# A change to a kernel

A Trainium2 kernel in Tile for eight cores. Each change is traced through the code before it is run; then its result is given, and at the end why.

## The inputs

From the reference program:

~~~python
D_MODEL = 1024
BATCH = 1
SEQ = 1024
DEPTH = 2
CHUNK = 64
Q_BLOCK = 128
HEAD_DIM = 64
N_FOX_HEADS = D_MODEL // HEAD_DIM
FOX_WIDTH = N_FOX_HEADS * HEAD_DIM
N_DIFF_HEADS = D_MODEL // (2 * HEAD_DIM)
DIFF_QK_WIDTH = N_DIFF_HEADS * HEAD_DIM
DIFF_V_DIM = 2 * HEAD_DIM
DIFF_WIDTH = N_DIFF_HEADS * DIFF_V_DIM
N_A_LAYERS = DEPTH // 2
N_B_LAYERS = DEPTH - N_A_LAYERS
NUM_BUCKETS = 32
MAX_DISTANCE = 128
RMS_EPS = 1e-6
NEG_INF = -1e30
kernel_name = "yoco_fox_diffattn_hybrid"
_drawn_inputs = setup_float32
def setup_float32(seed: int = 0) -> dict:
    key = jax.random.key(0)
    ks = jax.random.split(key, 24)
    f32 = jnp.float32
    D = D_MODEL
    a_in_cols = 4 * FOX_WIDTH + N_FOX_HEADS
    b_in_cols = 2 * DIFF_QK_WIDTH + DIFF_WIDTH
    kv_cols = 2 * DIFF_QK_WIDTH + DIFF_WIDTH
    def nrm(k, shape, scale):
        return jax.random.normal(k, shape, f32) * scale
    def gain(k, shape):
        return 1.0 + 0.05 * jax.random.normal(k, shape, f32)
    return {
        "x": jax.random.normal(ks[0], (BATCH, SEQ, D), f32),
        "a_norm": gain(ks[1], (N_A_LAYERS, D)),
        "a_w_in": nrm(ks[2], (N_A_LAYERS, D, a_in_cols), D ** -0.5),
        "a_b_f": jax.random.uniform(ks[3], (N_A_LAYERS, N_FOX_HEADS), f32, 1.0, 4.0),
        "a_q_norm": gain(ks[4], (N_A_LAYERS, HEAD_DIM)),
        "a_k_norm": gain(ks[5], (N_A_LAYERS, HEAD_DIM)),
        "a_w_out": nrm(ks[6], (N_A_LAYERS, FOX_WIDTH, D), FOX_WIDTH ** -0.5),
        "kv_norm": gain(ks[7], (D,)),
        "kv_w": nrm(ks[8], (D, kv_cols), D ** -0.5),
        "kv_k_norm": gain(ks[9], (2, HEAD_DIM)),
        "rel_bias": nrm(ks[10], (NUM_BUCKETS, 2, N_DIFF_HEADS), 0.5),
        "b_norm": gain(ks[11], (N_B_LAYERS, D)),
        "b_w_in": nrm(ks[12], (N_B_LAYERS, D, b_in_cols), D ** -0.5),
        "b_q_norm": gain(ks[13], (N_B_LAYERS, 2, HEAD_DIM)),
        "b_lam_q1": nrm(ks[14], (N_B_LAYERS, HEAD_DIM), 0.1),
        "b_lam_k1": nrm(ks[15], (N_B_LAYERS, HEAD_DIM), 0.1),
        "b_lam_q2": nrm(ks[16], (N_B_LAYERS, HEAD_DIM), 0.1),
        "b_lam_k2": nrm(ks[17], (N_B_LAYERS, HEAD_DIM), 0.1),
        "b_sub_norm": gain(ks[18], (N_B_LAYERS, DIFF_V_DIM)),
        "b_w_out": nrm(ks[19], (N_B_LAYERS, DIFF_WIDTH, D), DIFF_WIDTH ** -0.5),
    }
def setup_float32(seed=0):
    import zlib
    import numpy as np
    out = dict(_drawn_inputs(seed))
    spreads = {}
    factors = {'a_q_norm': 6.064,
     'a_k_norm': 5.214,
     'kv_k_norm': 2.72,
     'b_q_norm': 3.099,
     'b_lam_q1': 8.0,
     'b_sub_norm': 3.406}
    for name, (base, spread) in spreads.items():
        noise = np.random.default_rng([zlib.crc32(name.encode()), seed]).standard_normal(out[name].shape)
        drawn = base * np.exp(spread * noise) if base else spread * noise
        out[name] = __import__('jax').numpy.asarray(drawn.astype(out[name].dtype))
    for name, factor in factors.items():
        out[name] = (out[name] * factor).astype(out[name].dtype)
    return out
def setup_inputs():
    return {k: jnp.asarray(v).astype(jnp.bfloat16) for k, v in setup_float32(0).items()}
~~~

## The kernel

This version passes the check below.

~~~python
import math
import numpy as np
import ml_dtypes
import concourse.bass as bass
from concourse import mybir
AF = mybir.ActivationFunctionType
ALU = mybir.AluOpType
AX = mybir.AxisListType
F32 = mybir.dt.float32
F16 = mybir.dt.float16
BF = mybir.dt.bfloat16
S = 1024
D = 1024
NCH = 8
NH = 2
EPS = 1e-6
NEG = -1e30
MSC = 64.0
LAMBDA_INIT = 0.8 - 0.6 * math.exp(-0.3)
def input_shard_spec():
    return {"rel_bias": (None, None, ("core_a", "core_b", "hbm"))}
def _bucket(rel):
    n = abs(rel)
    b = 16 if rel > 0 else 0
    if n < 8:
        return b + n
    for v, lo in ((15, 91), (14, 64), (13, 46), (12, 32), (11, 23), (10, 16), (9, 12), (8, 8)):
        if n >= lo:
            return b + v
def _consts():
    p = np.arange(128)
    ident = np.eye(128, dtype=np.float32)
    m1 = np.where(p[None, :] > p[:, None], NEG, 0.0)
    ones = np.ones((128, 128))
    blk = np.kron(np.eye(2), np.ones((64, 64)))
    aug = np.zeros((128, 4))
    for h in range(2):
        aug[64 + 2 * h:66 + 2 * h, h] = MSC
        aug[96 + h, 2 + h] = MSC
    cb = np.concatenate([ident, m1, ones, blk, m1.T, aug], 1).astype(ml_dtypes.bfloat16)
    tri = (p[:, None] <= p[None, :]).astype(np.float32)
    cf = np.concatenate([tri, ones], 1).astype(np.float32)
    oh = np.zeros((32, 768), np.float32)
    for j in range(384):
        oh[_bucket(j - 255), j] += 1
        oh[_bucket(127 - j), 384 + j] += 1
    oh[15] -= 1.0
    return cb, cf, oh.astype(ml_dtypes.bfloat16)
class _Task:
    __slots__ = ("eng", "dur", "fn", "deps", "acq", "rel", "lat", "prio", "start", "end", "users", "idx", "left", "tail", "alt")
    def __init__(self, eng, dur, fn, deps, acq, rel, lat):
        self.eng, self.dur, self.fn, self.lat = eng, dur, fn, lat
        self.deps = [d for d in deps if d is not None]
        self.acq, self.rel = acq, rel
        self.users = []
        self.start = self.end = None
        self.alt = None
class _Plan:
    SLOTS = {"s": 4, "po": 2, "m": 2, "sq": 2, "f": 2, "gt": 2, "e": 2, "P": 6, "ctx": 3, "un": 2}
    TICK = 3413.0
    HOPS = {"PE": 200, "ACT": 175, "DVE": 155}
    PREFER = {}
    def __init__(self):
        self.tasks = []
        self.bonus = 0
    def hop(self, a, b):
        return 0 if a == b else self.HOPS.get(a, 100)
    def add(self, eng, dur, fn, deps=(), acq=(), rel=(), lat=0, alt=None):
        t = _Task(eng, dur, fn, deps, acq, rel, lat)
        t.alt = alt
        t.idx = len(self.tasks)
        kind = ".".join(w for w in fn.__qualname__.split(".")[2:] if w[0] not in "<d")
        t.prio = self.bonus + self.PREFER.get(kind, 0)
        self.tasks.append(t)
        return t
    def run(self):
        for t in self.tasks:
            for d in t.deps:
                d.users.append(t)
        for t in reversed(self.tasks):
            t.tail = t.dur + t.lat + max((u.tail + self.hop(t.eng, u.eng) for u in t.users), default=0)
            t.prio += t.tail
        for t in self.tasks:
            t.left = len(t.deps)
        free = {}
        cols = {}
        held = {k: [] for k in self.SLOTS}
        holder = {}
        ready = [t for t in self.tasks if t.left == 0]
        order = []
        while ready:
            cand = []
            for t in ready:
                opts = [(t.eng, t.dur, t.fn)] + list(t.alt or ())
                best = None
                for o in opts:
                    est = free.get(o[0], 0)
                    for d in t.deps:
                        est = max(est, d.end + d.lat + self.hop(d.eng, o[0]))
                    for a in t.acq:
                        h = held[a]
                        n = self.SLOTS[a]
                        if len(h) >= n:
                            r = h[len(h) - n]
                            est = max(est, float("inf") if r[0] is None else r[0] + 165)
                    if best is None or est + o[1] < best[0] + best[1][1]:
                        best = (est, o)
                cand.append((best[0], t, best[1]))
            lo = min(c[0] for c in cand)
            assert lo < float("inf"), "no task can run"
            first = min((c for c in cand if c[0] == lo), key=lambda c: -c[1].prio)
            est, t, opt = max((c for c in cand if c[2][0] == first[2][0] and c[0] <= lo + 60), key=lambda c: c[1].prio)
            t.eng, t.dur, t.fn = opt
            if t.eng == "PE":
                k = int(est // self.TICK)
                if k and cols.get(k - 1, 0) < 3060:
                    t.dur *= 1.6
                x = est
                while x < est + t.dur:
                    k = int(x // self.TICK)
                    y = min(est + t.dur, (k + 1) * self.TICK)
                    cols[k] = cols.get(k, 0) + (y - x) / t.dur * opt[1] / 0.52
                    x = y
            t.start, t.end = est, est + t.dur
            free[t.eng] = t.end
            for a in t.acq:
                slot = [None]
                held[a].append(slot)
                holder[t.idx, a] = slot
            for owner, a in t.rel:
                holder[owner.idx, a][0] = t.end
            ready.remove(t)
            order.append(t)
            for u in t.users:
                u.left -= 1
                if u.left == 0:
                    ready.append(u)
        assert len(order) == len(self.tasks)
        order.sort(key=lambda t: t.start)
        return order
def kernel(tc, ins, outs):
    nc = tc.nc
    out = outs[0]
    G = [list(range(8))]
    cb_np, cf_np, oh_np = _consts()
    cb_d = nc.inline_tensor(cb_np, name="cb")
    cf_d = nc.inline_tensor(cf_np, name="cf")
    oh_d = nc.inline_tensor(oh_np, name="oh")
    nc.scalar.preload_act_table_set("natural_log_exp_and_others")
    pid = nc.sync.partition_id()
    from contextlib import ExitStack
    with ExitStack() as es:
        cp = es.enter_context(tc.sbuf_pool(name="cp", bufs=1))
        wk = es.enter_context(tc.sbuf_pool(name="wk", bufs=2))
        pp = es.enter_context(tc.sbuf_pool(name="pp", bufs=6))
        wk3 = es.enter_context(tc.sbuf_pool(name="wk3", bufs=3))
        psS = es.enter_context(tc.psum_pool(name="psS", bufs=4))
        psO = es.enter_context(tc.psum_pool(name="psO", bufs=2))
        psM = es.enter_context(tc.psum_pool(name="psM", bufs=2))
        dp = es.enter_context(tc.tile_pool(name="dp", bufs=1, space=bass.MemoryType.DRAM))
        def mm(o, l, r, start=True, stop=True):
            nc.tensor.matmul(o, l, r, start=start, stop=stop)
        es.enter_context(tc.manual_schedule())
        U = {}
        own = {}
        for L in "AB":
            for j in range(2):
                U[L, j] = cp.tile([128, NCH, 8, 64], F16, name=f"U{L}{j}")
                own[L, j] = cp.tile([128, NCH, 64], F16, name=f"own{L}{j}")
        recv = {}
        for L in "AB":
            for j in range(2):
                recv[L, j] = cp.tile([128, 8, 64], F16, name=f"recv{L}{j}")
        fin = [cp.tile([64, 8, D], BF, name=f"fin{j}") for j in range(2)]
        shared = [t[:] for t in U.values()] + [t[:] for t in recv.values()] + [t[:] for t in fin]
        cc = es.enter_context(tc.collective(replica_groups=G, shared_outs=shared, sems=16))
        semi = iter(range(16))
        gra = cp.tile([8, 128], BF, name="gra")
        nc.scalar.dma_start(out=gra[:], in_=ins["a_norm"][0].rearrange("(c p) -> c p", p=128))
        cbt = cp.tile([128, 644], BF, name="cbt")
        nc.scalar.dma_start(out=cbt[:], in_=cb_d[:, :])
        grow = cp.tile([21, 128], BF, name="grow")
        for r, src in ((16, ins["a_q_norm"]), (17, ins["a_k_norm"])):
            nc.gpsimd.dma_start(out=grow[r:r + 1, :].rearrange("o (t d) -> o t d", t=2), in_=src[:, :].unsqueeze(1).broadcast_to([1, 2, 64]))
        nc.gpsimd.dma_start(out=grow[18:19, :], in_=ins["b_q_norm"][0].rearrange("t d -> (t d)").unsqueeze(0))
        nc.gpsimd.dma_start(out=grow[19:20, :], in_=ins["kv_k_norm"][:, :].rearrange("t d -> (t d)").unsqueeze(0))
        nc.gpsimd.dma_start(out=grow[20:21, :], in_=ins["b_sub_norm"][:, :])
        for r0, src in ((0, ins["b_norm"][0]), (8, ins["kv_norm"])):
            nc.gpsimd.dma_start(out=grow[r0:r0 + 8, :], in_=src.rearrange("(c p) -> c p", p=128))
        xo = cp.tile([128, D], BF, name="xo")
        xr = ins["x"][0].rearrange("(j r p) d -> j r p d", j=2, p=64)
        for j in range(2):
            nc.sync.dma_start(out=xo[j * 64:(j + 1) * 64, :], in_=xr[j, bass.ds(pid, 1), :, :].rearrange("o p d -> (o p) d"))
        cft = cp.tile([128, 256], F32, name="cft")
        trif, onesf = cft[:, 0:128], cft[:, 128:256]
        idb = cbt[:, 0:128]
        onesb, blkb = cbt[:, 256:384], cbt[:, 384:512]
        wA = cp.tile([128, NCH, 514], BF, name="wA")
        awr = ins["a_w_in"][0].rearrange("(c p) e -> p c e", p=128)
        for dst, g in ((256, 1), (0, 0), (384, 2)):
            nc.sync.dma_start(out=wA[:, :, dst:dst + 128], in_=awr[:, :, bass.ds(pid * 128 + g * 1024, 128)])
        bfb = cp.tile([128, 2], BF, name="bfb")
        nc.sync.dma_start(out=bfb[:], in_=ins["a_b_f"][0:1, bass.ds(pid * 2, 2)].broadcast_to([128, 2]))
        epst = cp.tile([128, 1], F32, name="epst")
        nc.vector.memset(epst[:], EPS)
        onet = cp.tile([128, 1], F32, name="onet")
        nc.vector.memset(onet[:], 1.0)
        id16 = cp.tile([128, 128], F16, name="id16t")
        qa, ka, va = {}, {}, {}
        for L in "AB":
            qa[L] = cp.tile([128, 2, S], F16, name=f"qa{L}")
            ka[L] = cp.tile([128, 2, S], F16, name=f"ka{L}")
        va["A"] = cp.tile([128, 8, 2, 65], F16, name="vaA")
        va["B"] = cp.tile([128, 8, 129], F16, name="vaB")
        sg = {L: cp.tile([128, S], F16, name=f"sg{L}") for L in "AB"}
        pre = cp.tile([128, 8, 2], F32, name="pre")
        nc.vector.memset(pre[:], 0.0)
        dz = cp.tile([128, 512], F16, name="dz")
        nc.vector.memset(dz[:], 0.0)
        nc.vector.memset(va["A"][:, :, :, 64:65], 1.0)
        nc.vector.memset(va["B"][:, :, 128:129], 1.0)
        nc.vector.memset(qa["A"][64:128, :, :], 0.0)
        nc.vector.memset(ka["A"][64:128, :, :], 0.0)
        def rsqrt(dst, src, scale, tmp):
            nc.scalar.activation(tmp, src, AF.Ln, bias=epst[0:src.shape[0], :], scale=scale)
            nc.scalar.activation(dst, tmp, AF.Exp, scale=-0.5)
        ssx = cp.tile([128, 1], F32, name="ssx")
        dg = cp.tile([128, 128], F16, name="dg")
        sqx = wk.tile([128, D], BF, name="sqx", tag="gt")
        nc.scalar.activation(sqx[:], xo[:], AF.Square, accum_out=ssx[:])
        rx = cp.tile([128, 2], F32, name="rx")
        rsqrt(rx[:, 0:1], ssx[:], 1.0 / D, rx[:, 1:2])
        nc.vector.tensor_copy(id16[:], idb)
        augf = cp.tile([128, 4], F32, name="augf")
        nc.vector.tensor_copy(augf[:], cbt[:, 640:644])
        gaf = cp.tile([128, 8], F32, name="gaf")
        pw = psM.tile([128, 512], F32, name="pw", tag="m")
        for k in range(12):
            mm(pw[:], dz[:, 0:128], dz[:])
        pga = psM.tile([128, 8], BF, name="pga", tag="m")
        nc.tensor.transpose(pga[:], gra[:], idb[0:8, 0:8])
        nc.vector.tensor_copy(gaf[:], pga[:])
        nc.vector.tensor_scalar(dg[:], id16[:], rx[:, 0:1], None, op0=ALU.mult)
        def bcast(dst, src, **pat):
            s = cc.sems[next(semi)]
            n = cc.remote_dma_broadcast_einops(dst, src, remote_sem=s, **pat)
            return lambda: cc.wait_inc(s, n, acquire=[dst])
        def allgather(L, j, k):
            cs = slice(4 * k, 4 * k + 4)
            return bcast(U[L, j][:, cs, :, :], own[L, j][:, cs, :], repeat="R p k c -> S p k R c")
        pts = [psS.tile([128, 4, 128], F32, name="pt", tag="s") for k in range(2)]
        for c in range(NCH):
            mm(pts[c // 4][:, c % 4, :], xo[:, c * 128:(c + 1) * 128], dg[:])
        waits = []
        for j in range(2):
            for k in range(2):
                cs = slice(4 * k, 4 * k + 4)
                nc.vector.tensor_tensor(own["A", j][:, cs, :], pts[k][:, :, j * 64:(j + 1) * 64], gaf[:, cs].unsqueeze(2).broadcast_to([128, 4, 64]), op=ALU.mult)
                waits.append(allgather("A", j, k))
            if j == 0:
                nc.vector.tensor_copy(wA[0:1, 0, 512:513], own["A", 0][0:1, 7, 0:1])
                nc.vector.tensor_copy(cft[0:1, 0:1], own["A", 0][0:1, 7, 0:1])
                nc.sync.dma_start(out=wA[:, :, 512:514], in_=awr[:, :, bass.ds(pid * 2 + 4096, 2)])
                nc.sync.dma_start(out=cft[:], in_=cf_d[:, :])
        nc.vector.tensor_copy(wA[0:1, 0, 128:129], own["A", 1][0:1, 7, 0:1])
        nc.sync.dma_start(out=wA[:, :, 128:256], in_=awr[:, :, bass.ds(pid * 128 + 3 * 1024, 128)])
        xT = cp.tile([128, NCH, 128], BF, name="xT")
        pt = psS.tile([128, NCH, 128], BF, name="ptx", tag="s")
        for c in range(NCH):
            nc.tensor.transpose(pt[:, c, :], xo[:, c * 128:(c + 1) * 128], idb)
        nc.scalar.copy(xT[:], pt[:])
        gf = cp.tile([128, 21], F32, name="gf")
        for k in range(6):
            mm(pw[:], dz[:, 0:128], dz[:])
        pg = psM.tile([128, 21], BF, name="pg", tag="m")
        nc.tensor.transpose(pg[:], grow[:], idb[0:21, 0:21])
        nc.vector.tensor_copy(gf[:], pg[:])
        for col, v in ((16, 0.125), (18, 0.125), (20, 1.0 - LAMBDA_INIT)):
            nc.vector.tensor_scalar(gf[:, col:col + 1], gf[:, col:col + 1], v, None, op0=ALU.mult)
        for k in range(2):
            mm(pw[:], dz[:, 0:128], dz[:])
        for wait in waits:
            wait()
        u0 = U["A", 0]
        wo = {"A": cp.tile([128, NCH, D], BF, name="woA"), "B": cp.tile([128, NCH, D], BF, name="woB")}
        wB = cp.tile([128, NCH, 512], F16, name="wB")
        wBr = wB[:].bitcast(BF)
        bwr = ins["b_w_in"][0].rearrange("(c p) e -> p c e", p=128)
        kvr = ins["kv_w"].rearrange("(c p) e -> p c e", p=128)
        oht = cp.tile([32, 768], BF, name="oht")
        relb = cp.tile([32, 2], BF, name="relb")
        lamv = cp.tile([128, 4, 64], BF, name="lamv")
        nc.sync.dma_start(out=oht[:], in_=oh_d[:, :])
        nc.sync.dma_start(out=relb[:], in_=ins["rel_bias"][:, :, 0])
        for k, nm in enumerate(("b_lam_q1", "b_lam_k1", "b_lam_q2", "b_lam_k2")):
            nc.sync.dma_start(out=lamv[:, k, :], in_=ins[nm][0:1, :].broadcast_to([128, 64]))
        nc.vector.tensor_copy(wo["A"][0:1, 0, 0:1], u0[0:1, 0, 0, 0:1])
        nc.vector.tensor_copy(wBr[0:1, 0, 0:512:64], u0[0:1, 0, 0, 0:8])
        nc.sync.dma_start(out=wo["A"][:], in_=ins["a_w_out"][0].rearrange("(c p) e -> p c e", p=128))
        nc.sync.dma_start(out=wBr[:, :, 256:320], in_=kvr[:, :, bass.ds(pid * 64, 64)])
        nc.sync.dma_start(out=wBr[:, :, 320:384], in_=kvr[:, :, bass.ds(pid * 64 + 512, 64)])
        nc.sync.dma_start(out=wBr[:, :, 0:64], in_=bwr[:, :, bass.ds(pid * 64, 64)])
        nc.sync.dma_start(out=wBr[:, :, 64:128], in_=bwr[:, :, bass.ds(pid * 64 + 512, 64)])
        nc.sync.dma_start(out=wBr[:, :, 384:512], in_=kvr[:, :, bass.ds(pid * 128 + 1024, 128)])
        nc.sync.dma_start(out=wBr[:, :, 128:256], in_=bwr[:, :, bass.ds(pid * 128 + 1024, 128)])
        nc.sync.dma_start(out=wo["B"][:], in_=ins["b_w_out"][0].rearrange("(c p) e -> p c e", p=128))
        plan = _Plan()
        PE, ACT, DVE, POOL, SP = "PE", "ACT", "DVE", "POOL", "SP"
        def T(eng, dur, fn, deps=(), acq=(), rel=(), lat=0, alt=None):
            return plan.add(eng, dur, fn, deps, acq, rel, lat, alt)
        def at(t):
            return plan.add("-%d" % len(plan.tasks), 0, lambda: None, lat=t)
        def cols(*ns):
            return sum(max(64, n) for n in ns) * 0.52
        def cA(n, sb=False):
            return (93 if sb else 52) + n * 0.833
        def cD(n):
            return 65 + n * 1.042
        arrive = {("A", 0): [at(0), at(1450)], ("A", 1): [at(3050), at(4700)]}
        loaded = {"wF": at(3250), "cft": at(5100), "gate": at(6550), "woA": at(13500), "small": at(8500), "wB": at(19500), "woB": at(26000)}
        augA = []
        for h in range(2):
            augA.append(T(DVE, 396, lambda h=h: nc.vector.tensor_scalar(qa["A"][64:96, h, :], qa["A"][64:96, h, :], augf[64:96, 0 + h:1 + h], None, op0=ALU.add)))
            augA.append(T(DVE, 396, lambda h=h: nc.vector.tensor_scalar(ka["A"][96:128, h, :], ka["A"][96:128, h, :], augf[96:128, 2 + h:3 + h], None, op0=ALU.add)))
        mW = cp.tile([128, 512], BF, name="mW")
        maskA = T(DVE, 250, lambda: nc.vector.memset(mW[:, 0:384], 0.0))
        maskA = T(DVE, 100, lambda: nc.vector.tensor_copy(mW[:, 384:512], cbt[:, 128:256]), [maskA])
        junk = dz[:].bitcast(BF)
        kT, qT, vT, sT, cT = {}, {}, {}, {}, {}
        zf = [cp.tile([128, 4, 2], F32, name=f"zf{j}") for j in range(2)]
        def proj(L, j):
            w = wA if L == "A" else wB
            u = U[L, j]
            js = slice(j * 512, (j + 1) * 512)
            gq, gk = (16, 17) if L == "A" else (18, 19)
            src = arrive[L, j]
            def wide(lo, dep):
                st = {}
                def part(k):
                    def fn():
                        if k == 0:
                            st["ps"] = psS.tile([128, 512], F32, name="wide", tag="s")
                        for c in range(2 * k, 2 * k + 2):
                            mm(st["ps"][:], w[:, c, lo:lo + 128], u[:, c, :, :].rearrange("p r t -> p (r t)"), start=c == 0, stop=c == NCH - 1)
                    return fn
                a = b = T(PE, cols(512) * 2, part(0), dep[:1] + dep[2:], acq=["s"])
                for k in range(1, 4):
                    b = T(PE, cols(512) * 2, part(k), [b] + (dep if k == 2 else []))
                return st, a, b
            def normed(lo, dst, g, dep):
                st, w0, w1 = wide(lo, dep)
                def square():
                    st["sq"] = wk.tile([128, 512], BF, name="sq", tag="sq")
                    nc.scalar.activation(st["sq"][:], st["ps"][:], AF.Square)
                def ones():
                    st["pn"] = psM.tile([128, 512], F32, name="pnq", tag="m")
                    mm(st["pn"][:], blkb, st["sq"][:])
                def ln():
                    st["f"] = wk.tile([128, 512], F32, name="rs", tag="f")
                    nc.scalar.activation(st["f"][:], st["pn"][:], AF.Ln, bias=epst[:], scale=1.0 / 64)
                def ex():
                    nc.scalar.activation(st["f"][:], st["f"][:], AF.Exp, scale=-0.5)
                def unit():
                    st["un"] = wk.tile([128, 512], F16, name="un", tag="un")
                    nc.vector.tensor_tensor(st["un"][:], st["ps"][:], st["f"][:], op=ALU.mult)
                def out(h, eng):
                    hs = slice(h * 64, h * 64 + 64)
                    def fn():
                        d, x, sc = dst[L][0:64, h, js], st["un"][hs, :], gf[hs, g:g + 1]
                        if eng == ACT:
                            nc.scalar.activation(d, x, AF.Copy, scale=sc)
                        else:
                            (nc.vector if eng == DVE else nc.gpsimd).tensor_scalar(d, x, sc, None, op0=ALU.mult)
                    return fn
                t = sq = T(ACT, cA(512), square, [w1], acq=["sq"])
                t = on = T(PE, cols(512), ones, [t], acq=["m"], rel=[(sq, "sq")])
                t = l = T(ACT, 571, ln, [t], acq=["f"], rel=[(on, "m")], lat=145)
                t = T(ACT, cA(512, True), ex, [t])
                t = n0 = T(DVE, cD(512), unit, [t], acq=["un"], rel=[(l, "f"), (w0, "s")])
                a = T(DVE, 265, out(0, DVE), [t], alt=[(ACT, 613, out(0, ACT)), (POOL, 1150, out(0, POOL))])
                b = T(DVE, 265, out(1, DVE), [t], alt=[(ACT, 613, out(1, ACT)), (POOL, 1150, out(1, POOL))])
                T("-", 0, lambda: None, [a, b], rel=[(n0, "un")])
                return [a, b]
            kT[L, j] = normed(256, ka, gk, src)
            qT[L, j] = normed(0, qa, gq, src)
            n = 130 if L == "A" else 128
            vts, zts = [], []
            for k in range(2):
                st = {}
                def vmm(t, k=k, st=st):
                    def fn():
                        if t == 0:
                            st["pv"] = psM.tile([128, 2, n], F32, name="pv", tag="m")
                        tt = 2 * k + t
                        for c in range(NCH):
                            mm(st["pv"][:, t, :], u[:, c, 2 * tt:2 * tt + 2, :].rearrange("p r t -> p (r t)"), w[:, c, 384:384 + n], start=c == 0, stop=c == NCH - 1)
                    return fn
                def vcp(eng, k=k, st=st):
                    i = j * 4 + 2 * k
                    if L == "A":
                        return lambda: eng(va[L][:, i:i + 2, :, 0:64], st["pv"][:, :, 0:128].rearrange("p t (h d) -> p t h d", h=2))
                    return lambda: eng(va[L][:, i:i + 2, 0:128], st["pv"][:, :, :])
                def zadd(k=k, st=st):
                    nc.vector.tensor_tensor(zf[j][:, 2 * k:2 * k + 2, :], st["pv"][:, :, 128:130], bfb[:].unsqueeze(1).broadcast_to([128, 2, 2]), op=ALU.add)
                a = T(PE, cols(n) * 8, vmm(0), src + [loaded["wF"]], acq=["m"])
                b = T(PE, cols(n) * 8, vmm(1), [a])
                z = T(DVE, 70, zadd, [b]) if L == "A" else None
                vts.append(T(DVE, cD(256), vcp(nc.vector.tensor_copy), [b, z], rel=[(a, "m")], alt=[(ACT, cA(256), vcp(nc.scalar.copy))]))
                zts.append(z)
            vT[L, j] = vts
            if L == "A":
                forget(j, zts)
            st, w0, w1 = wide(128, [src[0], src[1]] + ([loaded["gate"]] if L == "A" else []))
            def floor(st=st):
                st["gt"] = wk.tile([128, 512], F32, name="gt", tag="gt")
                nc.vector.tensor_scalar(st["gt"][:], st["ps"][:], -60.0, None, op0=ALU.max)
            def e1(st=st):
                st["e"] = wk.tile([128, 512], F32, name="e", tag="e")
                nc.scalar.activation(st["e"][:], st["gt"][:], AF.Exp, scale=-1.0)
            def e2(st=st):
                nc.scalar.activation(st["e"][:], st["e"][:], AF.Ln, bias=onet[:, :])
            def e3(st=st):
                nc.scalar.activation(st["e"][:], st["e"][:], AF.Exp, scale=-1.0)
            def gate(st=st):
                nc.gpsimd.tensor_tensor(sg[L][:, js], st["gt"][:], st["e"][:], op=ALU.mult)
            g0 = T(DVE, cD(512), floor, [w1], acq=["gt"], rel=[(w0, "s")])
            t = g1 = T(ACT, cA(512, True), e1, [g0], acq=["e"], lat=145)
            t = T(ACT, 613, e2, [t], lat=145)
            t = T(ACT, cA(512, True), e3, [t])
            sT[L, j] = T(POOL, 1200, gate, [t], rel=[(g0, "gt"), (g1, "e")])
        def forget(j, vts):
            st = {}
            def f1():
                st["na"] = cp.tile([128, 4, 2], F32, name=f"na{j}")
                nc.scalar.activation(st["na"][:], zf[j][:], AF.Abs)
                nc.scalar.activation(st["na"][:], st["na"][:], AF.Exp, scale=-1.0)
                nc.scalar.activation(st["na"][:], st["na"][:], AF.Ln, bias=onet[:, :])
            def f2(eng):
                def fn():
                    st["nl"] = cp.tile([128, 4, 2], F32, name=f"nl{j}")
                    eng.tensor_scalar(st["nl"][:], zf[j][:], 0.0, None, op0=ALU.min)
                    eng.tensor_tensor(st["nl"][:], st["na"][:], st["nl"][:], op=ALU.subtract)
                    for t in range(4):
                        i = j * 4 + t
                        if i < 7:
                            eng.tensor_tensor(pre[:, i + 1, :], pre[:, i, :], st["nl"][:, t, :], op=ALU.add)
                return fn
            def f3():
                st["pc"] = psM.tile([128, 4, 2], F32, name="pc", tag="m")
                mm(st["pc"][:], trif, st["nl"][:], start=True, stop=False)
                mm(st["pc"][:], onesf, pre[:, j * 4:j * 4 + 4, :], start=False, stop=True)
            def f4():
                hl = st["hl"] = cp.tile([128, 4, 2, 2], F16, name=f"hl{j}")
                nc.vector.tensor_scalar(hl[:, :, :, 0], st["pc"][:], 1.0 / MSC, None, op0=ALU.mult)
                nc.vector.scalar_tensor_tensor(hl[:, :, :, 1], st["pc"][:], 1.0 / MSC, hl[:, :, :, 0], op0=ALU.mult, op1=ALU.subtract)
            def f5():
                st["pr"] = psM.tile([4, 512], F32, name="pr", tag="m")
                for t in range(4):
                    mm(st["pr"][:, t * 128:(t + 1) * 128], st["hl"][:, t, :, :].rearrange("p a b -> p (a b)"), id16[:])
            def f6(h, eng):
                return lambda: eng(ka["A"][64:68, h, j * 512:(j + 1) * 512], st["pr"][:])
            a = T(ACT, 680, f1, vts)
            b = T(DVE, 870, f2(nc.vector), alt=[(POOL, 1100, f2(nc.gpsimd))], deps=[a, cT[j - 1][0] if j else None])
            c = T(PE, 300, f3, [b, loaded["cft"]], acq=["m"])
            d = T(DVE, 260, f4, [c], rel=[(c, "m")])
            res = [b]
            e = T(PE, 320, f5, [d], acq=["m"])
            for h in range(2):
                res.append(T(DVE, 598, f6(h, nc.vector.tensor_copy), [e] + res[1:], rel=[(e, "m")] if h else (), alt=[(ACT, 480, f6(h, nc.scalar.copy))]))
            cT[j] = res
        oT = {(L, j): cp.tile([128, 512], F16, name=f"oT{L}{j}") for L in "AB" for j in range(2)}
        msel = cp.tile([128, 16, 2], BF, name="msel")
        mxs = cp.tile([128, 16, 2, 2], F32, name="mxs")
        sub = cp.tile([128, 8, 3], F32, name="sub")
        recip = cp.tile([128, 16, 2], F32, name="recip")
        eT = {}
        def attn(L, i):
            W = (i + 1) * 128
            qs = slice(i * 128, W)
            nck = (W + 511) // 512
            z = i + (8 if L == "B" else 0)
            ms, mx, rv = msel[:, z, :], mxs[:, z, :, :], recip[:, z, :]
            j, tq = divmod(i, 4)
            dv = 64 if L == "A" else 128
            st = {}
            def s1(h, ck):
                n0, n1 = ck * 512, min(ck * 512 + 512, W)
                if L == "A":
                    bias = lambda: mW[:, 512 - (n1 - n0):512] if n1 == W else None
                else:
                    bias = lambda: T1[h][:, 640 - (W - n0):640 - (W - n1)] if W - n1 < 256 else None
                def fn():
                    ps = st["s1", h, ck] = psS.tile([128, 512], F32, name="s1", tag="s")
                    mm(ps[:, 0:n1 - n0], qa[L][:, h, qs], ka[L][:, h, n0:n1])
                def red():
                    o = ms[:, h:h + 1] if nck == 1 else mx[:, h, ck:ck + 1]
                    x, b = st["s1", h, ck][:, 0:n1 - n0], bias()
                    if b is None:
                        nc.vector.tensor_reduce(out=o, in_=x, axis=AX.X, op=ALU.max)
                    else:
                        nc.vector.tensor_tensor_reduce(junk[:, 0:n1 - n0], x, b, 1.0, -3.0e38, ALU.add, ALU.max, o)
                deps = [qT[L, j][h], kT[L, ck][h]]
                deps += [cT[ck][1 + h], augA[2 * h], augA[2 * h + 1], maskA] if L == "A" else [prepB]
                a = T(PE, cols(n1 - n0), fn, deps, acq=["s"])
                return T(DVE, cD(n1 - n0), red, [a], rel=[(a, "s")])
            red = [s1(h, ck) for h in range(NH) for ck in range(nck)]
            if nck > 1:
                red = [T(DVE, 70, lambda: nc.vector.tensor_tensor(ms, mx[:, :, 0], mx[:, :, 1], op=ALU.max), red)]
            def pmm():
                st["pm"] = psM.tile([2, 128], F32, name="pm", tag="m")
                mm(st["pm"][:], ms, idb)
            def row():
                nc.scalar.activation(qa[L][96:98, :, qs], st["pm"][:].unsqueeze(1).broadcast_to([2, 2, 128]), AF.Copy, scale=-1.0 / MSC)
            p = T(PE, 128, pmm, red, acq=["m"])
            rw = T(ACT, cA(256), row, [p], rel=[(p, "m")])
            def s2(h, ck):
                b0, b1 = ck * 4, min(ck * 4 + 4, i + 1)
                n = (b1 - b0) * 128
                w = []
                for kb in range(b0, b1):
                    w += [128] + ([128] if kb == i else [96] if L == "B" and kb == i - 1 else [])
                def fn():
                    if h == 0 and ck == 0:
                        st["bank"] = psO.tile([128, 512], F32, name="po")
                        st["po"] = st["bank"][:, 0:260].rearrange("p (h d) -> p h d", h=2)
                    ps = st["s2", h, ck] = psS.tile([128, 512], F32, name="s2", tag="s")
                    for kb in range(b0, b1):
                        o = ps[:, (kb - b0) * 128:(kb - b0 + 1) * 128]
                        ksl = slice(kb * 128, (kb + 1) * 128)
                        near = kb == i or (L == "B" and kb == i - 1)
                        mm(o, ka[L][:, h, ksl], qa[L][:, h, qs], start=True, stop=not near)
                        if near:
                            if L == "A":
                                mm(o, idb, cbt[:, 512:640], start=False, stop=True)
                            elif kb == i:
                                mm(o, idb, T2[h][:, 128:256], start=False, stop=True)
                            else:
                                mm(o[:, 0:96], idb, T2[h][:, 0:96], start=False, stop=True)
                def ex():
                    st["P", h, ck] = pp.tile([128, 512], BF, name="P")
                    nc.scalar.activation(st["P", h, ck][:, 0:n], st["s2", h, ck][:, 0:n], AF.Exp)
                def pv():
                    for kb in range(b0, b1):
                        v = va[L][:, kb, h, :] if L == "A" else va[L][:, kb, :]
                        mm(st["po"][:, h, 0:dv + 1], st["P", h, ck][:, (kb - b0) * 128:(kb - b0 + 1) * 128], v, start=kb == 0, stop=kb == i)
                a = T(PE, cols(*w), fn, [rw, st.get("sa")], acq=["s", "po"] if not st.get("first") else ["s"])
                if not st.get("first"):
                    st["first"] = a
                e = T(ACT, cA(n), ex, [a, st.get("ex")], acq=["P"], rel=[(a, "s")])
                st["sa"], st["ex"] = a, e
                x = T(PE, cols(dv + 1) * (b1 - b0), pv, [e, vT[L, ck][0], vT[L, ck][1], st.get("pv")], rel=[(e, "P")])
                st["pv"] = x
            for h in range(NH):
                for ck in range(nck):
                    s2(h, ck)
            def norm_a():
                nc.vector.reciprocal(rv, st["po"][:, :, dv])
                st["og"] = wk3.tile([128, 128], F16, name="og")
                nc.vector.tensor_tensor(st["og"][:].rearrange("p (h d) -> p h d", h=2), st["po"][:, :, 0:64], rv.unsqueeze(2).broadcast_to([128, 2, 64]), op=ALU.mult)
            def norm_b1():
                nc.vector.reciprocal(rv, st["po"][:, :, dv])
                nc.vector.tensor_tensor(rv[:, 1:2], rv[:, 1:2], neglam[:], op=ALU.mult)
                t1 = st["t1"] = wk3.tile([128, 128], F32, name="t1")
                nc.vector.tensor_scalar(t1[:], st["po"][:, 0, 0:128], rv[:, 0:1], None, op0=ALU.mult)
                t2 = st["t2"] = wk3.tile([128, 128], F32, name="t2")
                nc.vector.scalar_tensor_tensor(t2[:], st["po"][:, 1, 0:128], rv[:, 1:2], t1[:], op0=ALU.mult, op1=ALU.add)
                st["og"] = wk3.tile([128, 128], F16, name="og")
            def norm_b2():
                so = sub[:, i, :]
                nc.scalar.activation(st["t1"][:], st["t2"][:], AF.Square, accum_out=so[:, 0:1])
                rsqrt(so[:, 2:3], so[:, 0:1], 1.0 / 128, so[:, 1:2])
            def norm_b3():
                nc.vector.tensor_scalar(st["og"][:], st["t2"][:], sub[:, i, 2:3], None, op0=ALU.mult)
            def tr():
                if L == "A":
                    st["pt"] = st["bank"][:, 400:464].bitcast(F16)
                else:
                    st["pt"] = psM.tile([128, 128], F16, name="pto", tag="m")[:]
                nc.tensor.transpose(st["pt"], st["og"][:], id16[:])
            def ev():
                dst = oT[L, j][:, tq * 128:(tq + 1) * 128]
                if L == "A":
                    nc.vector.tensor_tensor(dst, st["pt"], sg[L][:, qs], op=ALU.mult)
                else:
                    nc.vector.scalar_tensor_tensor(dst, st["pt"], gf[:, 20:21], sg[L][:, qs], op0=ALU.mult, op1=ALU.mult)
            if L == "A":
                t = n0 = T(DVE, 410, norm_a, [st["pv"]], acq=["ctx"])
            else:
                t = n0 = T(DVE, 920, norm_b1, [st["pv"]], acq=["ctx"], rel=[(st["first"], "po")])
                t = T(ACT, 860, norm_b2, [t])
                t = T(DVE, 200, norm_b3, [t])
            x = T(PE, cols(128), tr, [t], acq=["m"] if L == "B" else (), rel=[(n0, "ctx")])
            eT[L, i] = T(DVE, 140 if L == "A" else 265, ev, [x, sT[L, j]], rel=[(x, "m") if L == "B" else (st["first"], "po")])
        rT = {}
        def a2a(L, j):
            st = {}
            def go():
                st["w"] = bcast(recv[L, j][:], oT[L, j][:], rearrange="R e (S c) -> S e R c")
            a = T(POOL, 300, go, [eT[L, i] for i in range(4 * j, 4 * j + 4)], lat=2100)
            rT[L, j] = T(POOL, 60, lambda: st["w"](), [a])
        hs = cp.tile([128, NCH, 64], BF, name="hs")
        hT = [cp.tile([128, NCH, 64], F32, name=f"hT{j}") for j in range(2)]
        def outproj(L, j, dst, resid, deps):
            res = []
            prev = None
            for k in range(2):
                st = {}
                for c in range(4):
                    def fn(c=c, k=k, st=st):
                        if c == 0:
                            st["ph"] = psM.tile([128, 4, 64], F32, name="ph", tag="m")
                        for e in range(NCH):
                            mm(st["ph"][:, c, :], wo[L][:, e, (4 * k + c) * 128:(4 * k + c + 1) * 128], recv[L, j][:, e, :], start=e == 0, stop=e == NCH - 1)
                    prev = T(PE, 266, fn, [prev] if prev else [rT[L, j], loaded["wo" + L]], acq=["m"] if c == 0 else ())
                    if c == 0:
                        first = prev
                cs = slice(4 * k, 4 * k + 4)
                res.append(T(DVE, cD(256), lambda cs=cs, st=st: nc.vector.tensor_tensor(dst[:, cs, :], st["ph"][:], resid[:, cs, :], op=ALU.add), [prev] + deps, rel=[(first, "m")]))
            return res
        hD = {}
        def hstage(j):
            st = {}
            a = outproj("A", j, hT[j], xT[:, :, j * 64:(j + 1) * 64], [])
            hD[j] = a
            def sq(k):
                def fn():
                    if k == 0:
                        st["hs"] = hs
                    cs = slice(4 * k, 4 * k + 4)
                    nc.scalar.activation(st["hs"][:, cs, :], hT[j][:, cs, :], AF.Square)
                return fn
            def ones():
                st["pn"] = psM.tile([128, 64], F32, name="pn", tag="m")
                for c in range(NCH):
                    mm(st["pn"][:], onesb, st["hs"][:, c, :], start=c == 0, stop=c == NCH - 1)
            def rs():
                lh = wk.tile([128, 64], F32, name="lh")
                st["rh"] = wk.tile([128, 64], F32, name="rh")
                rsqrt(st["rh"][:], st["pn"][:], 1.0 / D, lh[:])
            def mul(k):
                cs = slice(4 * k, 4 * k + 4)
                return lambda: nc.vector.tensor_tensor(own["B", j][:, cs, :], hT[j][:, cs, :], st["rh"][:].unsqueeze(1).broadcast_to([128, 4, 64]), op=ALU.mult)
            def go(k):
                def fn():
                    st["w", k] = allgather("B", j, k)
                return fn
            t0 = T(ACT, cA(256, True), sq(0), [a[0]])
            t = T(ACT, cA(256, True), sq(1), [a[1], t0])
            t = o = T(PE, cols(64) * 8, ones, [t], acq=["m"])
            t = T(ACT, 490, rs, [t], rel=[(o, "m")])
            m0 = T(DVE, cD(256), mul(0), [t])
            m1 = T(DVE, cD(256), mul(1), [t, m0])
            g0 = T(POOL, 300, go(0), [m0], lat=3100)
            g1 = T(POOL, 300, go(1), [m1], lat=4250)
            a0 = T(POOL, 60, lambda: st["w", 0](), [g0, g1])
            a1 = T(POOL, 60, lambda: st["w", 1](), [g1, a0])
            arrive["B", j] = [T("-", 0, lambda: None, [a0, foldB]), a1]
        def outstage(j):
            st = {}
            yT = cp.tile([128, NCH, 64], BF, name=f"yT{j}")
            a = outproj("B", j, yT, hT[j], hD[j])
            y = cp.tile([64, D], BF, name=f"y{j}")
            for k in range(2):
                ds = slice(k * 512, k * 512 + 512)
                def tr(k=k):
                    st["py", k] = psM.tile([64, 4, 128], BF, name="py", tag="m")
                    for c in range(4):
                        nc.tensor.transpose(st["py", k][:, c, :], yT[:, 4 * k + c, :], idb)
                def cpy(eng, k=k, ds=ds):
                    return lambda: eng(y[:, ds], st["py", k][:].rearrange("p a b -> p (a b)"))
                def go(k=k, ds=ds):
                    st["w", k] = bcast(fin[j][:, :, ds], y[:, ds], repeat="R p c -> S p R c")
                def wait(k=k):
                    st["w", k]()
                def store(ds=ds):
                    nc.sync.dma_start(out=out[0, j * 512:(j + 1) * 512, ds].rearrange("(r p) d -> p r d", p=64), in_=fin[j][:, :, ds])
                x = T(PE, 290, tr, [a[k]], acq=["m"])
                b = T(DVE, 335, cpy(nc.vector.tensor_copy), [x], rel=[(x, "m")], alt=[(ACT, 478, cpy(nc.scalar.copy))])
                t = T(POOL, 300, go, [b], lat=2950)
                t = T(POOL, 60, wait, [t])
                T(SP, 500, store, [t], lat=3700)
        T1, T2 = {}, {}
        neglam = cp.tile([128, 1], F32, name="neglam")
        for h in range(2):
            T1[h] = cp.tile([128, 640], F32, name=f"T1{h}")
            T2[h] = cp.tile([128, 256], BF, name=f"T2{h}")
        def prep_b():
            fills = []
            for t in (qa["B"], ka["B"]):
                for h in range(2):
                    z = T(POOL, 890, lambda t=t, h=h: nc.gpsimd.memset(t[64:128, h, :], 0.0))
                    if t is ka["B"]:
                        z = T(DVE, 340, lambda t=t, h=h: nc.vector.tensor_scalar(t[96:128, h, :], t[96:128, h, :], augf[96:128, 2 + h:3 + h], None, op0=ALU.add), [z])
                    fills.append(z)
            folds = []
            def fold(eng, c, g0, lo):
                return lambda: eng.tensor_scalar(wB[:, c, lo:lo + 256], wBr[:, c, lo:lo + 256], gf[:, g0 + c:g0 + c + 1], None, op0=ALU.mult)
            for g0, lo in ((8, 256), (0, 0)):
                for c in range(NCH):
                    folds.append(T(DVE, 200, fold(nc.vector, c, g0, lo), [loaded["wB"]], alt=[(POOL, 1000, fold(nc.gpsimd, c, g0, lo))]))
            st = {}
            def rbf():
                st["rb"] = cp.tile([32, 2, 128], BF, name="rb")
                nc.gpsimd.tensor_copy(st["rb"][:], relb[:].unsqueeze(2).broadcast_to([32, 2, 128]))
            r = T(POOL, 400, rbf, [loaded["small"]])
            last = []
            vbs = [cp.tile([128, 384], BF if k else F32, name=f"vb{k}") for k in range(2)]
            a = None
            for h in range(2):
                before = a
                cps = []
                for k in range(2):
                    def pbm(h=h, k=k):
                        st["pb", h, k] = psM.tile([128, 384], F32, name="pb", tag="m")
                        mm(st["pb", h, k][:], st["rb"][:, h, :], oht[:, k * 384:(k + 1) * 384])
                    def pbc(eng, h=h, k=k):
                        def fn():
                            st["vb", h, k] = vbs[k]
                            eng(st["vb", h, k][:], st["pb", h, k][:])
                        return fn
                    a = T(PE, 275, pbm, [r], acq=["m"])
                    cps.append(T(ACT, cA(384), pbc(nc.scalar.copy), [a, before] + cps, rel=[(a, "m")], alt=[(DVE, cD(384), pbc(nc.vector.tensor_copy))]))
                def scratch(h=h):
                    for k in range(2):
                        st["scr", h, k] = dp.tile([128, 384], BF if k else F32, name=f"scr{h}{k}")
                        nc.sync.dma_start(out=st["scr", h, k][:], in_=st["vb", h, k][:])
                def skewed(h=h):
                    def skew(k, off, n):
                        scr = st["scr", h, k]
                        return bass.AP(tensor=scr[:].tensor, offset=scr[:].offset + off, ap=[[383, 128], [1, n]])
                    nc.sync.dma_start(out=T1[h][:, 384:640], in_=skew(0, 127, 256))
                    nc.sync.dma_start(out=T2[h][:, 0:128], in_=skew(1, 255, 128))
                    nc.sync.dma_start(out=T2[h][:, 128:256], in_=skew(1, 127, 128))
                def chunk(h=h):
                    nc.gpsimd.memset(T1[h][0:64, 576:640], NEG)
                    nc.gpsimd.memset(T2[h][64:128, 128:192], NEG)
                fills.append(T(POOL, 400, lambda h=h: nc.gpsimd.memset(T1[h][:, 0:384], 0.0)))
                a = sc = T(SP, 600, scratch, cps, lat=2500)
                a = T(SP, 1200, skewed, [a], lat=2500)
                last.append(T(POOL, 120, chunk, [a]))
                a = sc
            def lam1():
                st["pl"] = cp.tile([128, 2, 64], F32, name="pl")
                lv = lamv[:].rearrange("p (a b) d -> p a b d", b=2)
                nc.vector.tensor_tensor(st["pl"][:], lv[:, :, 0, :], lv[:, :, 1, :], op=ALU.mult)
                st["ls"] = cp.tile([128, 2], F32, name="lsum")
                nc.vector.tensor_reduce(out=st["ls"][:], in_=st["pl"][:], axis=AX.X, op=ALU.add)
            def lam2():
                nc.scalar.activation(st["ls"][:], st["ls"][:], AF.Exp)
            def lam3():
                nc.vector.tensor_tensor(neglam[:], st["ls"][:, 1:2], st["ls"][:, 0:1], op=ALU.subtract)
                nc.vector.tensor_scalar(neglam[:], neglam[:], -LAMBDA_INIT, None, op0=ALU.add)
            a = T(DVE, 400, lam1, [loaded["small"]])
            a = T(ACT, 200, lam2, [a])
            a = T(DVE, 140, lam3, [a])
            return T("-prep", 0, lambda: None, last + [a] + fills), T("-fold", 0, lambda: None, folds)
        BONUS = {("A", 0): 40000, ("A", 1): 0, ("B", 0): 10000, ("B", 1): 0}
        prepB, foldB = prep_b()
        for L in "AB":
            for j in range(2):
                plan.bonus = BONUS[L, j]
                proj(L, j)
                for i in range(4 * j, 4 * j + 4):
                    attn(L, i)
                a2a(L, j)
                (hstage if L == "A" else outstage)(j)
        for t in plan.run():
            t.fn()
~~~

## The check

Each version is built for the chip and then run in the instruction-level simulator with its race detector on. The run must end, and the outputs must be finite and agree with the reference within bounds. A version can fail by a data race, a semaphore race, a deadlock, NaN or inf, wrong values, a read of memory that it has not written, or a refusal by the build. The simulator fills memory that was never written with NaN and refuses most reads of bytes that still belong to an earlier tile. Tile gives a tile its slot at its first write; tiles of one tag take their slots in the order in which the code first writes them, while other ready work may be reordered; a deadlock over slots is found when the kernel is built. The race detector takes semaphore waits and drains, with what follows from them, as order. Queue order serves between TensorE's matmuls and transposes, except in the row-tile case below; on another engine it does not order a compute instruction's write after an earlier compute instruction's read, whatever the distance. It also counts as data races, when nothing orders them, two engines on one PSUM bank and 32-partition quadrant, reads included; two matmuls from different row tiles of one tiling mode into one bank and quadrant; and two Pool instructions in which different Q7 cores both read or both write the same 16 partitions, the cores being counted from each operand's start partition. A wait on an engine's compute instruction covers its earlier compute instructions. Most reads of SBUF or PSUM bytes last written under another tensor's name are refused, padding included.

## Change 1, to the kernel above

~~~diff
--- before.py
+++ after.py
@@ -3,6 +3,8 @@
 import ml_dtypes
 import concourse.bass as bass
 from concourse import mybir
+from concourse.kernels.custom_comms.operand import DstId, remote_transfer
+from concourse.libnrt import PhysicalAddress, TRN2_NUM_CORES_PER_NODE, get_dma_mask_from_physical, logical_to_physical_core_id
 AF = mybir.ActivationFunctionType
 ALU = mybir.AluOpType
 AX = mybir.AxisListType
@@ -587,7 +589,7 @@
                 t = n0 = T(DVE, 410, norm_a, [st["pv"]], acq=["ctx"])
             else:
                 t = n0 = T(DVE, 920, norm_b1, [st["pv"]], acq=["ctx"], rel=[(st["first"], "po")])
-                t = T(ACT, 860, norm_b2, [t])
+                t = T(ACT, 750, norm_b2, [t])
                 t = T(DVE, 200, norm_b3, [t])
             x = T(PE, cols(128), tr, [t], acq=["m"] if L == "B" else (), rel=[(n0, "ctx")])
             eT[L, i] = T(DVE, 140 if L == "A" else 265, ev, [x, sT[L, j]], rel=[(x, "m") if L == "B" else (st["first"], "po")])
@@ -655,6 +657,23 @@
             a0 = T(POOL, 60, lambda: st["w", 0](), [g0, g1])
             a1 = T(POOL, 60, lambda: st["w", 1](), [g1, a0])
             arrive["B", j] = [T("-", 0, lambda: None, [a0, foldB]), a1]
+        def first_core(logical, node):
+            lo = logical - logical % 8
+            return [logical_to_physical_core_id(lo + r, node, trn_type="TRN2") for r in range(8)]
+        def table(node):
+            return [first_core(lg, node) for lg in range(TRN2_NUM_CORES_PER_NODE)]
+        arms = TRN2_NUM_CORES_PER_NODE * (1 if table(0) == table(1) else 4)
+        def to_first(dst, src, ds):
+            sem = cc.sems[next(semi)]
+            for arm in tc.SwitchCoreId([mybir.EngineType.Pool], n=arms):
+                me = arm.logical % 8
+                chip = first_core(arm.logical, arm.node_id_4 & 1)
+                pa = PhysicalAddress.from_phys(chip[0])
+                mask = get_dma_mask_from_physical(arm.pa.phys, chip[0])
+                cc.remote_dma_fused([remote_transfer(dst_ids=[DstId(rid=pa.rid, pnc=pa.pnc)], dma_engine_mask=mask, remote_sem=sem.sem, src=src[:, ds], dst=dst[:, me, ds])])
+                if me == 0:
+                    n = sum(bin(get_dma_mask_from_physical(c, chip[0])).count("1") for c in chip)
+                    cc.wait_inc(sem, n, acquire=[dst[:, :, ds]])
         def outstage(j):
             st = {}
             yT = cp.tile([128, NCH, 64], BF, name=f"yT{j}")
@@ -669,9 +688,9 @@
                 def cpy(eng, k=k, ds=ds):
                     return lambda: eng(y[:, ds], st["py", k][:].rearrange("p a b -> p (a b)"))
                 def go(k=k, ds=ds):
-                    st["w", k] = bcast(fin[j][:, :, ds], y[:, ds], repeat="R p c -> S p R c")
+                    to_first(fin[j], y, ds)
                 def wait(k=k):
-                    st["w", k]()
+                    pass
                 def store(ds=ds):
                     nc.sync.dma_start(out=out[0, j * 512:(j + 1) * 512, ds].rearrange("(r p) d -> p r d", p=64), in_=fin[j][:, :, ds])
                 x = T(PE, 290, tr, [a[k]], acq=["m"])
@@ -690,14 +709,14 @@
                 for h in range(2):
                     z = T(POOL, 890, lambda t=t, h=h: nc.gpsimd.memset(t[64:128, h, :], 0.0))
                     if t is ka["B"]:
-                        z = T(DVE, 340, lambda t=t, h=h: nc.vector.tensor_scalar(t[96:128, h, :], t[96:128, h, :], augf[96:128, 2 + h:3 + h], None, op0=ALU.add), [z])
+                        z = T(DVE, 396, lambda t=t, h=h: nc.vector.tensor_scalar(t[96:128, h, :], t[96:128, h, :], augf[96:128, 2 + h:3 + h], None, op0=ALU.add), [z])
                     fills.append(z)
             folds = []
             def fold(eng, c, g0, lo):
                 return lambda: eng.tensor_scalar(wB[:, c, lo:lo + 256], wBr[:, c, lo:lo + 256], gf[:, g0 + c:g0 + c + 1], None, op0=ALU.mult)
             for g0, lo in ((8, 256), (0, 0)):
                 for c in range(NCH):
-                    folds.append(T(DVE, 200, fold(nc.vector, c, g0, lo), [loaded["wB"]], alt=[(POOL, 1000, fold(nc.gpsimd, c, g0, lo))]))
+                    folds.append(T(DVE, 200, fold(nc.vector, c, g0, lo), [loaded["wB"]], alt=[(POOL, 895, fold(nc.gpsimd, c, g0, lo))]))
             st = {}
             def rbf():
                 st["rb"] = cp.tile([32, 2, 128], BF, name="rb")
@@ -735,9 +754,9 @@
                     nc.gpsimd.memset(T1[h][0:64, 576:640], NEG)
                     nc.gpsimd.memset(T2[h][64:128, 128:192], NEG)
                 fills.append(T(POOL, 400, lambda h=h: nc.gpsimd.memset(T1[h][:, 0:384], 0.0)))
-                a = sc = T(SP, 600, scratch, cps, lat=2500)
+                a = sc = T(SP, 600, scratch, cps + [loaded["woB"]], lat=2500)
                 a = T(SP, 1200, skewed, [a], lat=2500)
-                last.append(T(POOL, 120, chunk, [a]))
+                last.append(T(POOL, 170, chunk, [a]))
                 a = sc
             def lam1():
                 st["pl"] = cp.tile([128, 2, 64], F32, name="pl")
~~~

### Trace

1. The diff, hunk by hunk.
 - Imports: `DstId`, `remote_transfer`, `PhysicalAddress`, the core-id helpers.
 - `norm_b2`: planned duration 860 to 750.
 - New `first_core`, `table`, `arms`, `to_first`: a Pool switch over core ids, a remote DMA from `src[:, ds]` into `dst[:, me, ds]`, one of `cc.sems`, and a wait on the first core only.
 - `outstage`: `go` calls `to_first(fin[j], y, ds)`; `wait` becomes `pass`; `store` is unchanged.
 - `prep_b`: durations 340 to 396 (DVE), 1000 to 895 (POOL alternative), 120 to 170 (`chunk`); `scratch` gains the dependency `loaded["woB"]`.

2. Durations. They feed only `_Plan.run`, which decides issue order and which `alt` runs. Can a new order break a tag? Each owner acquires before its first write, and `held[a]` makes an acquirer wait for the release of the holder n places earlier. With 4 "s" slots, the fifth acquirer sees `h[len(h) - n]`, which is index 0; an unreleased holder gives infinity. `t.dur` does not enter that rule. The `alt` engines for the folds are DVE and GpSimd on SBUF `wB`/`wBr`, the same operands as before. The final sort by `t.start` keeps dependencies in order, because a dependent starts at or after `d.end`, and engine order follows `free`.

3. `loaded["woB"]` is `at(26000)`: a pseudo-engine task of duration 0 and latency 26000. `scratch` now starts no earlier than 26000. Can this close a cycle? `vbs` are `cp` tiles; the second head's copies depend on `before`, the first head's last `pbm`, and not on its `scratch`. The overwrite of `vb0` by h=1 could be planned before the store of h=0.
 - Lines: `a = sc = T(SP, 600, scratch, ...)`, then `a = T(SP, 1200, skewed, [a])`, and last `a = sc`. For h=1, `before = a` is therefore `sc` of h=0. The copies take `[a, before] + cps`, so they follow the scratch store of h=0. The code order stays store, then overwrite, and Tile adds the semaphore.

4. The delay also holds h=1's `pbm`: is a PSUM slot stuck? `pbm` depends on `r` alone and acquires "m"; the copy that releases it waits for `sc` of h=0. Two h=1 `pbm` tasks can therefore hold both "m" slots from early on until after 26000.
 - Does `sc` of h=0 need an "m" slot? Its `cps` are copies of h=0's two `pbm` tiles. If h=1's two took the slots first, h=0's could never acquire.
 - All four become ready together after `r`; h=0 tasks have the longer tail through `sc`, the h=1 copies, `sc` and `skewed`. The planner picks the highest `prio` among tied candidates, so h=0 comes first. Both h=0 copies then free their slots without waiting for `woB`.
 - The h=1 pair may then hold both slots until `sc` ends near 26600 plus 2500. That can delay "m" users such as `ones`, but `at` tasks always run and `sc` needs nothing more. It costs planned time and leaves no cycle. A planner with no runnable task would hit `assert lo < float("inf")`; a finite task remains here.

5. Semaphore supply: `sems=16`. The A gathers take 4, `a2a` for A takes 2, the B gathers 4, `a2a` for B 2. `to_first` runs for j=0,1 and k=0,1, taking 4, and `next(semi)` stands outside the arm loop. The total is 16, and each semaphore serves one exchange.

6. Destinations and count. Example with logical core 3: `me = 3`, `chip` is cores 0..7 in physical numbering, the target is `chip[0]`, and the source `y3[:, ds]` of [64, 512] goes to `fin[j][:, 3, ds]`, also [64, 512]. Core 0 writes column 0 through the same path, and core 7 column 7. The eight regions are disjoint; k=0 covers columns 0:512 and k=1 covers 512:1024.
 - Each sender uses `get_dma_mask_from_physical(arm.pa.phys, chip[0])`; the first core sums the set bits of the same mask over all eight of `chip`, itself included. If each engine in the mask posts one increment, n is the full total, so no subset can meet it. The Trainium skill states that participating engines finish independently and only the full count means all data landed.

7. Is the self-send missing from either side? `me == 0` first sends and then waits, so its own bits arrive. Nothing waits on cores 1..7, and their `sem` is not incremented.

8. Deadlock across cores. Core 0's Pool now waits inside `go`, before later Pool work. Other cores reach the same `go` after the same earlier Pool instructions, since the plan is common. What they need from core 0 for `y0` is the `a2a` of B,0, which core 0's Pool issued before this wait. The last exchange, j=1 k=1, needs the `a2a` of B,1, which precedes its `go` on all cores. For the sends that core 0 waits for, no core needs something that core 0 issues after that wait.

9. Store on core 0. `acquire=[dst[:, :, ds]]` covers all eight columns of the half; `store` reads `fin[j][:, :, ds]` and is emitted after the switch. Tile's dependency from the acquire to the SP DMA orders them. `y` is not rewritten after `cpy`, so the outgoing sends have no later writer.

10. Store on cores 1..7. Question: who writes `fin[j]` there? The old `bcast` filled it everywhere; the new transfer targets `chip[0]` alone. `store` has no guard, so seven cores copy bytes that no printed line writes. The simulator's fill there is NaN, and it goes only into those cores' own `out`.
 - No arithmetic and no later exchange reads it, and core 0 does not depend on it. Whether the check looks at all eight outputs, or refuses such a DMA read, is not printed. `fin` is a `shared_outs` tile, and each `fin{j}` is the only tile of its name in the pool `cp`, so the bytes belong to no other tile.

11. Operand legality: the remote DMA reads and writes SBUF, bf16 to bf16, on 64 partitions. The switch involves Pool only. The arm count is TRN2's cores per node, times 1 or 4. The body per arm is a transfer and sometimes a wait.

12. Weighing. The plan changes keep slots and order; semaphores, counts and columns agree; no wait cycle is found. The riskiest access is the unguarded store on cores 1..7, which would show as unwritten bytes or NaN if those outputs are examined. On the gathering core the line `cc.wait_inc(sem, n, acquire=[dst[:, :, ds]])` closes the read. The forecast is a pass with the result taken from the first core, with real doubt left by step 10.

Verdict before the run: it passes the check (chance of passing: 60 in 100).

### Result

The version read memory that it had not written, or went out of bounds.

~~~text
concourse.bass_interp.WorkerFailure: Worker process crashed during simulation: 2 (exit code 1), 3 (exit code 1), 4 (exit code 1), 5 (exit code 1), 6 (exit code 1), 7 (exit code 1), 8 (exit code 1)
Worker 2 raised RuntimeError: Attempt to read data for sbuf tensor fin0_134 (id: 18) accessed memory that's uninitialized
(The other workers' errors are in this exception's `raised`, and on stderr.)
~~~

## Trying a fix

Step 10 found it: `fin0_134` is `fin[0]`, and workers 2 to 8, seven of eight, match the cores outside `me == 0`. The unguarded `store` reads it there. A repair can confine the store to the gathering arm, where `acquire` already orders it.

~~~diff
--- before.py
+++ after.py
@@ -664,5 +664,5 @@
             return [first_core(lg, node) for lg in range(TRN2_NUM_CORES_PER_NODE)]
         arms = TRN2_NUM_CORES_PER_NODE * (1 if table(0) == table(1) else 4)
-        def to_first(dst, src, ds):
+        def to_first(dst, src, ds, res):
             sem = cc.sems[next(semi)]
             for arm in tc.SwitchCoreId([mybir.EngineType.Pool], n=arms):
@@ -675,4 +675,5 @@
                     n = sum(bin(get_dma_mask_from_physical(c, chip[0])).count("1") for c in chip)
                     cc.wait_inc(sem, n, acquire=[dst[:, :, ds]])
+                    nc.gpsimd.dma_start(out=res, in_=dst[:, :, ds])
         def outstage(j):
             st = {}
@@ -689,14 +690,11 @@
                     return lambda: eng(y[:, ds], st["py", k][:].rearrange("p a b -> p (a b)"))
                 def go(k=k, ds=ds):
-                    to_first(fin[j], y, ds)
+                    to_first(fin[j], y, ds, out[0, j * 512:(j + 1) * 512, ds].rearrange("(r p) d -> p r d", p=64))
                 def wait(k=k):
                     pass
-                def store(ds=ds):
-                    nc.sync.dma_start(out=out[0, j * 512:(j + 1) * 512, ds].rearrange("(r p) d -> p r d", p=64), in_=fin[j][:, :, ds])
                 x = T(PE, 290, tr, [a[k]], acq=["m"])
                 b = T(DVE, 335, cpy(nc.vector.tensor_copy), [x], rel=[(x, "m")], alt=[(ACT, 478, cpy(nc.scalar.copy))])
                 t = T(POOL, 300, go, [b], lat=2950)
                 t = T(POOL, 60, wait, [t])
-                T(SP, 500, store, [t], lat=3700)
         T1, T2 = {}, {}
         neglam = cp.tile([128, 1], F32, name="neglam")
~~~

Only the arm that gathers a half now reads it, after that arm's full count, so no core reads an unwritten `fin`. The store moves to the Pool queue, whose wait may hold core 0 inside `go`; its own send precedes that wait, and for the sends awaited there peers need only its earlier Pool work. Semaphores stay at 16. The remaining doubt is whether outputs of cores 1 to 7, now unwritten, are examined, and whether a local DMA in one arm joins cleanly. Chance of passing: 77 in 100.

The patched version passed the check.

The run confirms that only the seven other cores' reads of `fin` failed the check, and that their unwritten outputs are accepted; it was not run on a chip. The patch cures the fault: the store now sits in the arm that gathers. It gives up the store's place on the sync queue and its planned `SP` task. On the first core the Pool queue now waits there for the slices, ahead of its later work.

## Why change 1 failed

The check fails a read of unwritten SBUF, even where the bytes only go to a core's own `out`. Before the change, `bcast(fin[j][:, :, ds], y[:, ds], repeat="R p c -> S p R c")` filled all eight slices on every core, so the unguarded `store` was safe. On a chip the seven cores would likely have stored leftover bytes, while the first core's output was complete. No chip run tested that.

The trace in hindsight. Step 10 reached the place and let it go. It answered that "no printed line writes" those bytes, then claimed that whether the check "refuses such a DMA read, is not printed". It is printed: the check fails a read of memory that the version has not written, and each core runs `store`. Being a `shared_outs` tile says nothing about being written. The forecast should have been a failure by a read of memory that the version had not written.

Other steps need correction. Step 8 says that core 0's Pool "now waits inside `go`"; in the failing version `cc.wait_inc` itself holds no engine, and later accesses to the buffers in `acquire=` wait. The patched version does make Pool wait there, through the store. Step 7's "Nothing waits on cores 1..7" is also off: a dependent after the join, there `store`, waits for the largest announced count, and the join pads the other arms up to it, so `sem` rises on those cores too. Step 3 first says that `before` is the first head's last `pbm`; it is that head's `scratch` task, as the step's own bullet then finds. In step 4 the default hop of 100 moves the earliest end of `sc` from 26600 to 26700. The count of 16 semaphores holds.

To carry over. When an all-core push becomes a push to one core, list every unguarded reader of the destination on the other cores and find who writes those bytes there. Where nobody writes them, a reader whose result is unused can still fail this check.
